# A change to a kernel

A Trainium2 kernel in raw Bass. Each change is traced through the code before it is run; then its result is given, and at the end why.

## The inputs

From the reference program:

~~~python
D_MODEL = 1024
BATCH = 1
SEQ = 512
DEPTH = 1
N_META = 16
BLOCK = 128
META_PAD = BLOCK - N_META
HEAD_DIM = 64
SB_HEADS = (D_MODEL // 2) // HEAD_DIM
RWKV_HEADS = (D_MODEL // 2) // HEAD_DIM
SB_WIDTH = SB_HEADS * HEAD_DIM
RWKV_WIDTH = RWKV_HEADS * HEAD_DIM
MIX_WIDTH = SB_WIDTH + RWKV_WIDTH
D_FF = 2816
W_LORA = 32
A_LORA = 32
G_LORA = 96
N_RWKV_COLS = 3 * RWKV_WIDTH + W_LORA + A_LORA + G_LORA
IN_COLS = 3 * SB_WIDTH + N_RWKV_COLS
RMS_EPS = 1e-6
LNX_EPS = 64e-5
GRID_W = 64
A_HEADS = 4
B_HEADS = 8
NA_ROWS_MAX = 8
NA_COLS = 16
C_HEADS = 8
C_KV_HEADS = 2
WINDOW = 128
T5_BUCKETS = 32
T5_MAX_DIST = 128
N_BRANCH = 3
BRANCH_W = 512
A_COLS = 3 * A_HEADS * 2 * HEAD_DIM
B_COLS = 3 * B_HEADS * HEAD_DIM
C_COLS = (C_HEADS + 2 * C_KV_HEADS) * HEAD_DIM
IN_COLS_2 = A_COLS + B_COLS + C_COLS
EPS = 1e-6
NEG = -1e30
_drawn_inputs = setup_inputs
def setup_inputs(seed=0):
    out = dict(first_inputs(seed))
    for name, value in second_inputs(seed + 1).items():
        if name != "x":
            out[name + "_2"] = value
    return out
def setup_inputs(seed=0):
    import zlib
    import numpy as np
    out = dict(_drawn_inputs(seed))
    spreads = {}
    factors = {'ffn1_norm': 4.651,
     'mix_norm': 2.909,
     'rwkv_w_up': 3.522,
     'rwkv_k_k': 20.167,
     'rwkv_k_a': 2.77,
     'rwkv_lnx_w': 21.291,
     'rwkv_lnx_b': 21.362,
     'ffn2_norm': 6.824,
     'lambda_q2_2': 4.614,
     'lambda_k2_2': 175.288,
     'subln_gain_2': 2.885,
     'sink_logits_2': 66.333,
     'norm_ffn2_2': 3.049}
    for name, (base, spread) in spreads.items():
        noise = np.random.default_rng([zlib.crc32(name.encode()), seed]).standard_normal(out[name].shape)
        drawn = base * np.exp(spread * noise) if base else spread * noise
        out[name] = __import__('jax').numpy.asarray(drawn.astype(out[name].dtype))
    for name, factor in factors.items():
        out[name] = (out[name] * factor).astype(out[name].dtype)
    return out
~~~

## The kernel

This version passes the check below. Parts that the changes do not touch are left out, as marked.

~~~python
import itertools
import math
from contextlib import ExitStack
import numpy as np
import concourse.bass as bass
from concourse import mybir
F32 = mybir.dt.float32
F32R = mybir.dt.float32r
ALU = mybir.AluOpType
ACT = mybir.ActivationFunctionType
AX = mybir.AxisListType
D = 1024
DT = D // 128
NM, SEQ = 16, 512
L = NM + SEQ
HALF = L // 2
DFF = 2816
FT = DFF // 128
HD = 64
# ... lines 20 to 27 left out
TOK = [(0, NM)] + [(NM + 128 * i, 128) for i in range(SEQ // 128)]
FULL, REAL = "all tokens", "real tokens"
NR, NSPLIT = 4, 3
SLOT = 1024
NREL = L + SEQ - 1
FRONT = CH - NM
LP = FRONT + L
VECS = {}
def _vec_columns():
    at = 0
# ... lines 38 to 95 left out
def weight_plan(dram):
# ... lines 97 to 119 left out
    some("w_out_2", DT)
    swiglu("ffn2_gate_2", "ffn2_up_2", "ffn2_down_2")
    return plan
def unit_places(dram):
    return {name: i for i, (name, _) in enumerate(weight_plan(dram))}
SEMAPHORES = (
    ["load", "cst", "eps", "small", "gate_up", "rows", "stored"]
    + [f"x{k}" for k in range(DT)] + [f"w_in{i}" for i in range(NR)]
    + ["w_hi", "w_lo", "w_used",
# ... lines 129 to 139 left out
GOES_ON = {"m1": ("lora", 8), "m2": ("knorm", 5), "gated": ("rkb", 4), "a_z": ("sb_z", 24),
# ... lines 141 to 143 left out
           "yh": ("kroot", 1), "over": ("kn", 1), "srec": ("lw", 0), "nt1": ("ran", 4), "nt2": ("am", 4),
           "fin": ("kp", 4), "a_sum": ("sb_scan", 8), "vr_sum": ("sb_diff", 8),
           "a_y": ("rk", 4), "a_den": ("chi", 4), "a_inv": ("rho", 4), "a_scl": ("bonus", 4),
           "a_nl": ("guard", 1), "vr_inv": ("rec", 1), "yl": ("ends", 4),
           "g_scaled": ("nb", 9), "g_prod": ("xc", 9), "g_sum": ("t1", 9), "m_lo": ("rs", 9),
# ... lines 149 to 153 left out
        self.engine, self.sems, self.passed = engine, sems, {}
    def wait_ge(self, name, value):
        if value > self.passed.get(name, 0):
            self.passed[name] = value
            self.engine.wait_ge(self.sems[name], value + GOES_ON.get(name, ("", 0))[1])
def taken_in_turn(takes, slots):
    at = {}
    for i, (name, _) in enumerate(takes):
        at[name] = (i % slots, takes[i - slots][1] if i >= slots else ("load", 0))
    return at
ROOTS = [2, 4, 5, 8, 7, 10, 11, 12]
FFN = [(FULL, "ffn1_gate", "ffn1_up", "ffn1_down", 0, 0), (REAL, "ffn2_gate", "ffn2_up", "ffn2_down", 2, 2),
       (FULL, "ffn1_gate_2", "ffn1_up_2", "ffn1_down_2", 3, 4),
       (REAL, "ffn2_gate_2", "ffn2_up_2", "ffn2_down_2", 6, 6)]
ROWS_OF_GRID = "all tokens, halves of whole rows"
# ... lines 169 to 177 stand in the diff
def mixer_order(units, engine):
    return [(units[r - late], step) for r in range(len(units) + 5) for late, step in STEPS[engine]
            if 0 <= r - late < len(units)]
def mixer_counts(units):
    count, made = {}, {}
    def event(name, *keys):
        made[name] = made.get(name, 0) + 1
        for key in keys:
            count[name, key] = made[name]
    for u, step in mixer_order(units, "PE"):
        kind, h, i = u
        heads = kind in ("a", "b", "c")
        if step == "scores" and kind == "a":
            event("a_z", (u, 0))
        if step == "scores" and heads:
# ... lines 193 to 197 left out
    for u, step in mixer_order(units, "ACT"):
        kind, h, i = u
# ... lines 200 to 210 left out
        if step == "yh" and kind in ("b", "c") and i == 3:
            event("yh", (4 if kind == "b" else 8) + h)
    for u, step in mixer_order(units, "DVE"):
        kind, h, i = u
        if step == "out" and kind == "a":
            event("a_y", u)
# ... lines 217 to 233 left out
        if step == "yl" and kind in ("b", "c") and i == 3:
            event("yl", (4 if kind == "b" else 8) + h)
    return count
def build(nc, dram, out):
    ctx = ExitStack()
    with ctx:
        S = {name: ctx.enter_context(nc.semaphore("s_" + name)) for name in SEMAPHORES}
        S.update({name: S[old] for name, (old, _) in GOES_ON.items()})
# ... lines 242 to 244 left out
        def place(name, at, *shape, dtype=F32):
            n = -(-int(np.prod(shape)) // 8) * 8
            assert at % 8 == 0 and at + n <= total_cols, (name, at, n, total_cols)
            while name in names:
                name += "_"
            names.add(name)
            t = nc.alloc_sbuf_tensor_at(name, [128, *shape], dtype, offset=base + 4 * at)
            return t[tuple(slice(None) for _ in range(len(shape) + 1))], at + n
        X, at = place("X", 0, DT, L)
        WR, at = place("WR", at, NR, SLOT)
        WH, at = place("WH", at, NSPLIT, SLOT, dtype=F32R)
        WL, at = place("WL", at, NSPLIT, SLOT, dtype=F32R)
        CST, at = place("CST", at, NCONST)
        VEC, at = place("VEC", at, NVEC)
        RT, at = place("RT", at, L)
        TMP, at = place("TMP", at, 4, L)
        SM, at = place("SM", at, 64)
        ENDS, at = place("ENDS", at, 4, 1 + SEQ // CH)
# ... lines 263 to 265 left out
        NHI, at = place("NHI", at, DT, L, dtype=F32R)
        NLO, at = place("NLO", at, DT, L, dtype=F32R)
        FREE = at
        ACC_2, _ = place("ACC_2", total_cols // 8 * 8 - 2 * L, L)
        ACC, _ = place("ACC", (total_cols - L) // 8 * 8, L)
        HH, at = place("HH", FREE, FT, L, dtype=F32R)
        HL, at = place("HL", at, FT, L, dtype=F32R)
        META, at = place("META", at, 2, DT, NM)
        FOLD, at = place("FOLD", at, 24)
        assert at <= total_cols // 8 * 8 - 2 * L
        PS = ctx.enter_context(nc.psum_tensor("PS", [128, 8, 512], F32))
        bias_rows = nc.dram_tensor("bias_rows", [2, 12, NREL], F32).ap()
        Y, KEEP = place("Y", FREE, DT, L)
        QK, at = place("QK", KEEP, 8, L)
        V, at = place("V", at, 5, 512)
        AT_RKV = at
        GAP = AT_RKV - KEEP
        CHANNELS, at = place("CHANNELS", KEEP, GAP + 12 * LP)
        RKV = CHANNELS[:, GAP:].rearrange("p (a n) -> p a n", a=12)
        WA, at = place("WA", at, L)
        XG, AFTER_XG = place("XG", at, L)
        RAW, _ = place("RAW", AFTER_XG, 2, L + 1)
        LORA, _ = place("LORA", AFTER_XG + 4 * L, 2, 512)
        KEEPS, at = place("KEEPS", AT_N, 4, 1344)
        PROD, at = place("PROD", at, 1344)
        RENEW, at = place("RENEW", at, 1344)
        assert at <= FREE
        AFTER, _ = place("AFTER", AFTER_XG, 1792)
        TURNED = [TMP.rearrange("p a n -> p (a n)")[:, 0:1792], AFTER]
        KAPPA, BETA = (CHANNELS[:, 4 * LP * i:4 * LP * (i + 1)].rearrange("p (a n) -> p a n", a=4) for i in range(2))
        LORA_G, at = place("LORA_G", KEEP + 8 * LP, 512)
        ST, at = place("ST", at, 2, 4, HD)
        assert at <= AT_RKV
        BOTH = CHANNELS[:, 0:2 * GAP].rearrange("p (w n) -> p w n", w=2)
        KROOT, _ = place("KROOT", AFTER_XG + 4 * L + 1024, HALF)
        BONUS, AFTER_BONUS = place("BONUS", AFTER_XG, 4, L)
        DEC, at = place("DEC", AT_N, 4, L)
        T, at = place("T", at, 12, L)
        assert at <= FREE
# ... lines 305 to 324 left out
        at = chunk_home(0, AT_N, None)
        at = chunk_home(1, at, None)
        at = chunk_home(2, at, 0)
        assert at <= FREE
        at = chunk_home(3, AFTER_BONUS, 768)
        assert at <= (total_cols - L) // 8 * 8
        RS, SA = (flat_tmp[:, 1536 + 256 * i:1792 + 256 * i].rearrange("p (a n) -> p a n", a=4) for i in range(2))
        STT, _ = place("STT", KEEP + 8 * LP + 1024, 4, HD)
        CEN, at = place("CEN", AFTER_BONUS, 4, L)
        HROOT, _ = place("HROOT", at, 128)
        YHI, _ = place("YHI", KEEP, DT, L, dtype=F32R)
        YLO, _ = place("YLO", AT_RKV, DT, L, dtype=F32R)
        QK2, at = place("QK2", FREE, 22, L)
        VA, at = place("VA", at, 5, 512)
        VB, at = place("VB", at, 5, 512)
        VC, AFTER_V = place("VC", at, 5, 128)
        ROWS, at = place("ROWS", AFTER_V, 2, NREL)
        HOT, at = place("HOT", at, NREL)
        TAB, at = place("TAB", at, 12)
        WIN, at = place("WIN", at, NREL)
        YL, at = place("YL", AFTER_V, 8, SEQ, dtype=F32R)
        VT, _ = place("VT", AFTER_V + 8 * SEQ - 64, 4, L)
        OA, at = place("OA", at, 16, 128)
        VMB, at = place("VMB", at, 6, 128)
        STAT, at = place("STAT", at, 6, 5, 2)
        NSINK, at = place("NSINK", at, NH)
        NORMS, at = place("NORMS", at, 4, 16)
        SQUARED, at = place("SQUARED", at, 128)
        assert at <= total_cols
        flat = TMP.rearrange("p a n -> p (a n)")
# ... lines 355 to 363 stand in the diff
        BIAS, at = place("BIAS", at, 3, 544)
        assert at <= FREE
        SINK = SM[:, 8:16]
        def cst(name, rows=128, cols=128):
            return CST[0:rows, CONSTS[name]:CONSTS[name] + cols]
        def vec(name, i=0, lo=0, hi=128):
            return VEC[lo:hi, VECS[name] + i:VECS[name] + i + 1]
        def pcols(pair, R, lo=0, hi=128):
            return PS[lo:hi, 2 * pair:2 * pair + 2, 0:HALF] if R is FULL else PS[lo:hi, 2 * pair, 0:SEQ]
        def tcols(t, R):
            return t.rearrange("p (a b) -> p a b", a=2) if R is FULL else t[:, NM:L]
        def v2(t):
            return t.rearrange("p (a b) -> p a b", a=2)
        def two(pair):
            return PS[:, 2 * pair:2 * pair + 2, 0:HALF]
        def spans(pair, R):
# ... lines 380 to 383 left out
            return [(PS[:, 2 * pair, 0:SEQ], NM, L)]
# ... lines 385 to 430 left out
        takes += [(("w_out_2", m), ("w_added", DT + m + 1)) for m in range(DT)]
# ... lines 432 to 442 left out
        for m in range(DT):
            takes += [(("g", m, 0), ("g_sum", 2 * m + 1)), (("g", m, 1), ("g_sum", 2 * m + 2)),
                      (("g", m, 2), ("m_lo", m + 1))]
# ... lines 446 to 451 left out
        units = mixer_units()
        count = mixer_counts(units)
        heads_of = [u for u in units if u[0] in ("a", "b", "c")]
        place_of = {u: k for k, u in enumerate(heads_of)}
        def ahead(u, n):
            k = place_of[u] - n
# ... lines 458 to 462 left out
        def pe_product(e, q, pair_name, parts, halves, R, done, ready=None):
            pair, free = pair_of[pair_name]
            q.wait_ge(*free)
            kt, total = 0, sum(n for _, n in parts)
# ... lines 467 to 494 left out
        def pe_spread(e, q, s, R):
            pair, _ = pair_of["root", s]
# ... lines 497 to 502 left out
        def act_root(e, q, s, R):
            pair, _ = pair_of["root", s]
# ... lines 505 to 509 left out
        def act_spread(e, q, s, R):
            pair, _ = pair_of["root", s]
            q.wait_ge("spread", s + 1)
            e.activation(RT[:, NM:L], PS[:, 2 * pair, 0:SEQ], ACT.Copy).then_inc(S["rt"], 1)
            if R is FULL:
                e.activation(RT[:, 0:NM], PS[:, 2 * pair + 1, 0:NM], ACT.Copy).then_inc(S["rt"], 1)
# ... lines 516 to 519 left out
        def act_split(e, q, i):
            if i < len(plan):
                w = plan[i][1].shape[1]
                q.wait_ge(f"w_in{i % NR}", 16 * (i // NR + 1))
                q.wait_ge("w_used", i - NSPLIT + 1)
                e.activation(WH[:, i % NSPLIT, 0:w], WR[:, i % NR, 0:w], ACT.Copy).then_inc(S["w_hi"], 1)
        def dve_split(e, q, i):
            if i < len(plan):
                w = plan[i][1].shape[1]
                q.wait_ge("w_hi", i + 1)
                e.tensor_tensor(WL[:, i % NSPLIT, 0:w], WR[:, i % NR, 0:w],
                                WH[:, i % NSPLIT, 0:w].bitcast(F32), ALU.subtract).then_inc(S["w_lo"], 1)
# ... lines 532 to 539 left out
        def pool_squares(e, q, s, R):
            for k in range(1, DT):
                slot, _ = tmp_of["sq", s, k]
# ... lines 543 to 546 left out
        def act_gained(e, q, gain, k, R):
            hi, x = tcols(NHI[:, k, :], R), tcols(X[:, k, :], R)
            e.activation(hi, x, ACT.Copy, scale=vec(gain, k)).then_inc(S["n_hi"], 1)
        def dve_gained(e, q, ng, gain, k, R):
            hi, lo, x = (tcols(t[:, k, :], R) for t in (NHI, NLO, X))
            q.wait_ge("n_hi", DT * ng + k + 1)
            e.scalar_tensor_tensor(out=lo, in0=x, scalar=vec(gain, k), in1=hi.bitcast(F32), op0=ALU.mult,
                                   op1=ALU.subtract).then_inc(S["n_lo"], 1)
# ... lines 555 to 558 left out
        def act_to_meta(e, q, m):
            e.activation(NHI[:, m, NM:L], X[:, m, NM:L], ACT.Copy, scale=GAINS[:, m:m + 1]).then_inc(S["n_hi"], 1)
# ... lines 561 to 566 left out
            if m == 0:
                q.wait_ge("meta_gain", 1)
                e.activation(NHI[:, :, 0:NM], META[:, 0], ACT.Copy).then_inc(S["meta_hi"], 1)
                e.activation(META[:, 1], X[:, :, 0:NM], ACT.Square).then_inc(S["meta_sq"], 1)
        def dve_to_meta(e, q, m):
# ... lines 572 to 576 left out
            e.scalar_tensor_tensor(out=NLO[:, m, NM:L], in0=X[:, m, NM:L], scalar=GAINS[:, m:m + 1],
                                   in1=NHI[:, m, NM:L].bitcast(F32), op0=ALU.mult, op1=ALU.subtract).then_inc(S["n_lo"], 1)
            if m == 1:
                q.wait_ge("meta_hi", 1)
                e.tensor_tensor(NLO[:, :, 0:NM], META[:, 0], NHI[:, :, 0:NM].bitcast(F32),
                                ALU.subtract).then_inc(S["meta_lo"], 1)
# ... lines 583 to 585 left out
        def pool_to_meta(e, q):
            for k in range(1, DT):
                for s, dst in ((3, ACC), (4, ACC_2)):
                    done = 21 + 2 * k - 4 + s
                    slot, _ = tmp_of["sq", s, k]
# ... lines 591 to 593 left out
        def pe_two_roots(e, q):
            _, free = pair_of["root", 4]
# ... lines 596 to 627 left out
        def act_folded_spread(e, q):
            q.wait_ge("spread", 4)
            e.activation(RT[:, NM:L], PS[:, 2 * TWO_PAIR, 0:SEQ], ACT.Copy).then_inc(S["rt"], 1)
            e.activation(RT[:, 0:NM], PS[:, 2 * TWO_PAIR + 1, 0:NM], ACT.Copy).then_inc(S["rt"], 1)
# ... lines 632 to 639 left out
        def act_old_spread(e, q):
            q.wait_ge("spread", 5)
            e.activation(ACC_2[:, NM:L], PS[:, 2 * pair_of["root", 3][0], 0:SEQ], ACT.Copy).then_inc(S["rt"], 1)
        def pe_ffn(e, q, f):
            R, gate, up, down, ng, s = FFN[f]
            for m in range(FT):
                if m == 0 and f == 2:
                    q.wait_ge("meta_lo", 1)
                pe_product(e, q, ("gate", f, m), [((gate, m), DT)], norm_halves, R, "w_used",
# ... lines 649 to 655 left out
                pe_product(e, q, ("up", f, m), [((up, m), DT)], norm_halves, R, "w_used")
# ... lines 657 to 660 left out
            for m in range(DT):
                pe_product(e, q, ("down", f, m), [((down, m, a), (min(a + SLOT, DFF) - a) // 128) for a in DOWN],
                           lambda k: (HH[:, k, :], HL[:, k, :]), R, "w_used",
                           (lambda k: ("h_lo", FT * f + k + 1)) if m == 0 else None)
        def act_ffn(e, q, f, after):
            R, gate, up, down, ng, s = FFN[f]
            for m in range(FT):
                slot, _ = tmp_of["h", f, m]
                tt = tcols(TMP[:, slot, :], R)
# ... lines 670 to 682 left out
                e.activation(tt, tt, ACT.Silu).then_inc(S["silu"], 1)
                q.wait_ge("h2", FT * f + m + 1)
                e.activation(tcols(HH[:, m, :], R), tt, ACT.Copy).then_inc(S["h_hi"], 1)
# ... lines 686 to 690 left out
        def dve_ffn(e, q, f, after):
            R, gate, up, down, ng, s = FFN[f]
            for m in range(FT):
                slot, free = tmp_of["h", f, m]
                tt = tcols(TMP[:, slot, :], R)
# ... lines 696 to 702 left out
                q.wait_ge("w_used", U[gate, m] + 1)
                q.wait_ge("rt", ROOTS[s])
                q.wait_ge(*free)
                e.tensor_tensor(tt, pcols(pair_of["gate", f, m][0], R), tcols(RT, R),
                                ALU.mult).then_inc(S["scaled"], 1)
                q.wait_ge("silu", done)
                q.wait_ge("w_used", U[up, m] + 1)
                e.tensor_tensor(tt, tt, pcols(pair_of["up", f, m][0], R), ALU.mult).then_inc(S["h1"], 1)
                q.wait_ge("h1", done)
                e.tensor_tensor(tt, tt, tcols(RT, R), ALU.mult).then_inc(S["h2"], 1)
                q.wait_ge("h_hi", done)
                e.tensor_tensor(tcols(HL[:, m, :], R), tt, tcols(HH[:, m, :], R).bitcast(F32),
                                ALU.subtract).then_inc(S["h_lo"], 1)
# ... lines 716 to 719 left out
            for m in range(DT):
                for a in DOWN:
                    dve_split(e, q, U[down, m, a] + 2)
                q.wait_ge("w_used", U[down, m, DOWN[-1]] + 1)
# ... lines 724 to 737 left out
        def pe_values(e, q, name, cols):
            per = SLOT // cols
            taken = [pair_of[name, x] for x in range(3)]
            for _, free in taken:
                q.wait_ge(*free)
            for u in range(DT // per):
# ... lines 744 to 754 left out
                last.then_inc(S["w_used"], 1)
        def act_values(e, q, name, cols, dst, s, done):
            units = DT // (SLOT // cols)
            for u in range(units):
                act_split(e, q, U[name, u] + 2)
            q.wait_ge("w_used", U[name, units - 1] + 1)
            q.wait_ge("rt", ROOTS[s])
            for t, (a, n) in enumerate(TOK):
                pair, _ = pair_of[name, t // 2]
                e.activation(dst[0:n, t, :], PS[0:n, 2 * pair + t % 2, 0:cols], ACT.Copy,
                             scale=RCOL[0:n, t:t + 1]).then_inc(S[done], 1)
        def dve_head(e, q, name, sem, i, dst, by, s):
            q.wait_ge("w_used", U[name] + 1)
# ... lines 768 to 770 left out
        def dve_grid_head(e, q, name, i, at, by):
            pair, _ = pair_of["head", "qk2", i]
            q.wait_ge("w_used", U[name] + 1)
# ... lines 774 to 780 left out
        def pe_project_1(e, q):
            for i, name in enumerate(heads_1):
                pe_product(e, q, ("head", "qk", i), [(name, DT)], norm_halves, FULL, "w_used",
# ... lines 784 to 789 left out
            for i, name in enumerate(shift_1):
                pe_product(e, q, ("shift", i), [(name, DT)], norm_halves, FULL, "w_used")
# ... lines 792 to 801 left out
        def dve_project_1(e, q):
# ... lines 803 to 812 left out
            for i, name in enumerate(shift_1):
# ... lines 814 to 821 left out
                q.wait_ge("w_used", U[name] + 1)
# ... lines 823 to 828 left out
                e.tensor_tensor(TMP[0:rows, slot, :], RAW[0:rows, r, 0:L], RAW[0:rows, r, 1:L + 1],
                                ALU.subtract).then_inc(S["sh_diff"], 1)
# ... lines 831 to 841 left out
        for kind, p in ("z", 0), ("z", 1), ("t", 0), ("z", 2), ("v", 0), ("t", 1), ("z", 3), ("v", 1), ("t", 2), ("v", 2), ("t", 3), ("v", 3):
            parts = {"z": [(x, 0) for x in range(3)], "t": [(x, y) for x in range(2) for y in range(4)], "v": [(0, 0)]}
            sb_order += [(kind, p, x, y) for x, y in parts[kind]]
        def pe_breaking(e, q):
# ... lines 846 to 848 left out
            for kind, p, x, y in sb_order:
# ... lines 850 to 872 left out
                if kind == "v":
                    q.wait_ge("sb_pt", 8 * p + 8)
                    q.wait_ge("sb_copy", p)
                    pieces = [(NM, 0, 0, 0, SEQ)]
                    for j in range(4):
                        pieces += [(127, j + 1, sb_place[j], 128 * j, 128)]
                        if j < 3:
                            pieces += [(128, j + 1, sb_place[j] + 128, 128 * j + 128, SEQ - 128 * j - 128)]
# ... lines 881 to 887 left out
        def act_breaking(e, q):
# ... lines 889 to 891 left out
            for kind, p, x, y in sb_order:
# ... lines 893 to 900 left out
                if kind == "t":
# ... lines 902 to 906 left out
                    e.activation(TURNED[x][0:rows, at:at + w], PS[0:rows, 4 + n % 3, 0:w],
                                 ACT.Copy).then_inc(S["sb_pt"], 1)
        def dve_breaking(e, q):
            q.wait_ge("sb_ends", 5)
            def copied(p):
                q.wait_ge("sb_val", p + 1)
                e.tensor_copy(Y[:, p, NM:L], PS[:, 7, 0:SEQ]).then_inc(S["sb_copy"], 1)
            for h in range(NH):
# ... lines 915 to 922 left out
                e.tensor_tensor(KEEPS[:, h % 4, 0:1343], PROD[:, 1:1344], PROD[:, 0:1343],
                                ALU.subtract).then_inc(S["sb_diff"], 1)
            copied(2)
            copied(3)
        def pool_breaking(e, q):
            q.wait_ge("w_used", U["in_wag", 1] + 1)
# ... lines 929 to 1199 left out
        def act_rwkv(e, q):
            for c, k in mixed_order:
                NB, XC, TU, BCV, LT, PM, VH = chunk_homes[c % 4]
                if k == 1:
                    for g in range(2):
# ... lines 1205 to 1208 left out
                        e.activation(at, PS[:, chunk_bank["tr", c, g][0], 0:512 - 256 * g],
                                     ACT.Copy).then_inc(S["bcv"], 1)
                if k == 2:
                    q.wait_ge("xv", c + 1)
                    q.wait_ge("rs", c - 3)
                    e.activation(VH, four(chunk_bank["xv", c][0]), ACT.Copy).then_inc(S["vh"], 1)
                if 3 <= k < 13 and k % 2 == 1:
                    x = (k - 3) // 2
                    q.wait_ge("half", pm_at[c, x])
                    e.activation(PM, four(chunk_bank["half", c, x][0]), ACT.Copy).then_inc(S["pm"], 1)
                if k == 14:
                    q.wait_ge("solved", c + 1)
                    q.wait_ge("outs", c - 1)
                    e.activation(SA, four(chunk_bank["solve", c][0]), ACT.Copy, scale=-1.0).then_inc(S["sa"], 1)
                if k == 15 and c > 0:
                    t0 = NM + CH * (c - 1)
                    q.wait_ge("outs", c)
                    e.activation(Y[:, 4:8, t0:t0 + CH], four(chunk_bank["outs", c][0]), ACT.Copy).then_inc(S["yb"], 1)
# ... lines 1227 to 1263 left out
                    e.tensor_tensor(STT, four(chunk_bank["update", c][0]), ST[:, c % 2], ALU.add).then_inc(S["grown"], 1)
# ... lines 1265 to 1327 left out
        def act_head_norm(e, q):
# ... lines 1329 to 1333 left out
            for c in range(4):
                e.activation(CEN[:, c, NM:L], PS[:, CEN_BANK[c], :], ACT.Copy, scale=vec("lnx_w", c)).then_inc(S["mean"], 1)
            q.wait_ge("m2", 1)
            e.activation(HROOT, PS[:, SUM_BANK, 0:128], ACT.Sqrt, bias=EPSV[:, 1:2], scale=1.0 / HD).then_inc(S["sdev"], 1)
            for c in range(4):
                q.wait_ge("fin", c + 1)
                e.activation(YHI[:, 4 + c, NM:L], Y[:, 4 + c, NM:L], ACT.Copy).then_inc(S["y_hi"], 1)
        def dve_head_norm(e, q):
# ... lines 1342 to 1344 left out
            for k in range(4):
                e.tensor_copy(YHI[:, k, NM:L], Y[:, k, NM:L]).then_inc(S["y_hi"], 1)
                q.wait_ge("y_hi", k + 1)
                e.tensor_tensor(YLO[:, k, NM:L], Y[:, k, NM:L], YHI[:, k, NM:L].bitcast(F32),
                                ALU.subtract).then_inc(S["y_lo"], 1)
# ... lines 1350 to 1362 left out
            def rest(c):
                q.wait_ge("y_hi", 4 + c + 1)
                e.tensor_tensor(YLO[:, 4 + c, NM:L], Y[:, 4 + c, NM:L], YHI[:, 4 + c, NM:L].bitcast(F32),
                                ALU.subtract).then_inc(S["y_lo"], 1)
# ... lines 1367 to 1374 left out
        def pe_out(e, q, name, halves, ready):
            parted = PARTED if name == "w_out" else 0
            for k in range(4, DT):
                for m in range(parted):
                    last = pe_out_part(e, q, m, k, False)
                    if k == DT - 1:
                        last.then_inc(S["w_used"], 1)
            for m in range(parted, DT):
                pe_product(e, q, (name, m), [((name, m), DT)], halves, REAL, "w_used", ready if m == 0 else None)
# ... lines 1384 to 1390 left out
        def dve_out(e, q, name, gain, ng, first):
            for m in range(DT):
                if name != "w_out" or m > 0:
                    dve_split(e, q, U[name, m] + 2)
                q.wait_ge("w_used", U[name, m] + 1)
                e.tensor_tensor(X[:, m, NM:L], PS[:, out_bank(name, m), 0:SEQ], X[:, m, NM:L],
# ... lines 1397 to 1403 left out
        def pe_project_2(e, q):
            for i, name in enumerate(heads_2):
                pe_product(e, q, ("head", "qk2", i), [(name, DT)], norm_halves,
                           ROWS_OF_GRID if name[0] in ("b_q", "b_k", "b_v") else FULL, "w_used",
# ... lines 1408 to 1435 left out
        def act_project_2(e, q):
            for i, name in enumerate(heads_2):
# ... lines 1438 to 1445 left out
                if i == 20:
                    for t, cols in enumerate(grid_tiles):
# ... lines 1448 to 1452 left out
                        e.activation(dst, PS[0:n, 2 * pair_of["b_t", t // 2][0] + t % 2, :], ACT.Copy).then_inc(S["v_out2"], 1)
# ... lines 1454 to 1456 left out
        def dve_project_2(e, q):
# ... lines 1458 to 1483 left out
            e.scalar_tensor_tensor(out=SM[:, 4:5], in0=SM[:, 3:4], scalar=-lam_init, in1=SM[:, 2:3], op0=ALU.add,
                                   op1=ALU.subtract).then_inc(S["lam"], 1)
            e.tensor_scalar(SM[:, 5:6], vec("subln"), 1.0 - lam_init, None, ALU.mult).then_inc(S["lam"], 1)
        def pool_project_2(e, q):
# ... lines 1488 to 1507 left out
            q.wait_ge("w_used", U["c_v", 0] + 1)
# ... lines 1509 to 1512 left out
            used = s // 2 + 1
            return s % 2, ("hank%d" % (s % 2), 16 * used if s < 4 else 32 + 64 * (used - 2))
        def blocks_of(u):
            kind, h, i = u
            return 4 if kind == "a" else 2 if kind == "b" else min(i + 1, 3) - max(i - 1, 0) + 1
        def p_slot(u):
            return 2 * place_of[u] % 6
        def probs(u, x):
            kind, h, i = u
            if kind == "a":
                return P[:, p_slot(u) + x, :]
            total = NM + 128 * blocks_of(u)
            return P[:, p_slot(u):p_slot(u) + 2, :].rearrange("p a n -> p (a n)")[:, x * total:(x + 1) * total]
        def parts_of(u, x):
            w = 128 * blocks_of(u)
# ... lines 1528 to 1543 stand in the diff
            return NORMS[:, 0, place_of[u]:place_of[u] + 1]
        def window_of(u):
            kind, h, i = u
            if kind == "b":
                return slice(NM + 8 * SEEN[i], NM + 8 * SEEN[i] + 256)
            return slice(NM + 128 * max(i - 1, 0), NM + 128 * (min(i + 1, 3) + 1))
        def halves_of_heads(p):
            return [slice(HD * x, HD * x + HD) for x in range(2)]
        def value_tile(u, x, y):
            kind, h, i = u
            if kind == "c":
                g = h // 2
                return VC[:, 1 + max(i - 1, 0) + y, HD * g:HD * g + HD]
            cols = slice(128 * h + HD * x, 128 * h + HD * x + HD)
            if i in (0, 3):
                return VB[:, 1 + (2 if i == 3 else 0) + y, cols]
            return VBO[:, i - 1 + y, cols]
        def pe_mixers(e, q):
# ... lines 1562 to 1564 left out
            for u, step in mixer_order(units, "PE"):
                kind, h, i = u
                heads = kind in ("a", "b", "c")
                if step == "turn" and heads:
                    slot, n = p_slot(u), blocks_of(u)
                    q.wait_ge("a_scl", count["a_scl", u])
                    q.wait_ge("a_pt", 2 * place_of[u])
# ... lines 1572 to 1586 left out
                if step == "values" and heads:
                    slot, n, o = place_of[u] % 2, blocks_of(u), out_of(u)
                    q.wait_ge("a_pt", count["a_pt", u])
# ... lines 1590 to 1605 left out
                if step == "scores" and heads:
                    banks = score_banks(u)
                    if kind == "a":
                        for half in range(2):
                            cols = slice(half * HALF, (half + 1) * HALF)
                            if ahead(u, 1):
                                done = "a_sum" if half else "a_min"
                                q.wait_ge(done, count[done, (ahead(u, 1), 1)])
# ... lines 1614 to 1619 left out
                    else:
                        before = ahead(u, 1 if ahead(u, 2)[0] == "a" and ahead(u, 1)[0] == "a" else 2)
                        q.wait_ge("a_sum", count["a_sum", (before, 1)])
# ... lines 1623 to 1628 left out
        def act_mixers(e, q):
            for u, step in mixer_order(units, "ACT"):
                kind, h, i = u
                heads = kind in ("a", "b", "c")
                if step == "pt" and heads:
                    slot, n = place_of[u] % 2, blocks_of(u)
                    q.wait_ge("a_turn", count["a_turn", u])
                    if ahead(u, 2):
                        q.wait_ge("a_val", count["a_val", ahead(u, 2)])
                    if kind == "c":
                        wide = PT[:, slot, 0:768].rearrange("p (x n) -> p x n", x=2)[:, :, 0:128 * n]
                        e.activation(wide, PS[:, 4:6, 0:128 * n], ACT.Copy).then_inc(S["a_pt"], 1)
                    else:
                        e.activation(PT[:, slot, 0:512], PS[:, 4, :], ACT.Copy).then_inc(S["a_pt"], 1)
                    meta = NM if kind == "a" else 2 * NM
                    q.wait_ge("pad", 2)
                    e.activation(PT[0:meta, slot, 768:896], PS[0:meta, 5, 384:512], ACT.Copy).then_inc(S["a_pt"], 1)
                if step == "exp" and heads:
                    for x in range(2):
                        p = probs(u, x)
                        q.wait_ge("a_sum", count["a_sum", (u, x)])
                        into = l_first(u) if kind == "a" and x == 0 else stat(u, 2, x)
                        e.activation(p, p, ACT.Exp, bias=stat(u, 0, x), scale=-1.0, accum_out=into).then_inc(S["a_exp"], 1)
                    if kind == "c":
                        q.wait_ge("a_sink", count["a_sink", u])
                        e.activation(stat(u, 3, 0, 2), stat(u, 3, 0, 2), ACT.Exp).then_inc(S["a_sexp"], 1)
                if step == "square" and kind == "a":
                    k = place_of[u]
                    q.wait_ge("a_y", count["a_y", u])
                    if ahead(u, 1):
                        q.wait_ge("a_sq", count["a_sq", ahead(u, 1)])
                    e.activation(SQUARED, OA[:, k, :], ACT.Square, accum_out=NORMS[:, 1, k:k + 1]).then_inc(S["a_sq"], 1)
                if step == "yh" and kind in ("b", "c") and i == 3:
# ... lines 1662 to 1670 stand in the diff
            q.wait_ge("a_z", count["a_z", (u, 0 if kind == "a" else 1)])
            if ahead(u, 3):
                q.wait_ge("a_turn", count["a_turn", ahead(u, 3)])
            if kind == "a":
                strip, loaded = strip_of(u)
                q.wait_ge(*loaded)
                for half in range(2):
                    cols = slice(half * HALF, (half + 1) * HALF)
                    bias = backwards(strip, 527 + 128 * i - half * HALF, [(1, HALF)])
                    q.wait_ge("a_z", count["a_z", (u, half)])
                    for x in range(2):
                        if half:
                            q.wait_ge("a_min", count["a_min", (u, x)])
                        e.tensor_tensor_reduce(P[:, slot + x, cols], PS[:, 2 * half + x, 0:HALF], bias, -1.0,
                                               stat(u, 1, x) if half else -3 * NEG, ALU.add, ALU.min,
# ... lines 1686 to 1693 left out
            if kind == "c":
# ... lines 1695 to 1705 left out
                for x in range(2):
                    q.wait_ge("a_min", count["a_min", (u, x)])
# ... lines 1708 to 1711 left out
                q.wait_ge("a_sum", count["a_sum", (u, 1)])
                e.tensor_tensor(stat(u, 3, 0, 2), stat(u, 0, 0, 2), SINK[:, 2 * h:2 * h + 2],
                                ALU.add).then_inc(S["a_sink"], 1)
        def dve_mixers(e, q):
# ... lines 1716 to 1718 left out
            for u, step in mixer_order(units, "DVE"):
                kind, h, i = u
                heads = kind in ("a", "b", "c")
                if step == "out" and kind == "a":
                    q.wait_ge("a_val", count["a_val", u])
                    e.tensor_copy(OA[:, place_of[u], :], out_of(u)).then_inc(S["a_y"], 1)
                if step == "soft" and heads:
                    dve_soft(e, q, u)
                if step == "join" and kind == "a":
                    slot = p_slot(u)
                    q.wait_ge("a_exp", count["a_exp", (u, 1)])
                    e.reciprocal(stat(u, 4, 1), stat(u, 2, 1)).then_inc(S["a_inv"], 1)
                    q.wait_ge("lam", 4)
                    q.wait_ge("a_inv", count["a_inv", u])
                    e.scalar_tensor_tensor(out=stat(u, 3, 1), in0=stat(u, 4, 1), scalar=SM[:, 4:5], in1=l_first(u),
                                           op0=ALU.mult, op1=ALU.mult).then_inc(S["a_nl"], 1)
                    q.wait_ge("a_nl", count["a_nl", u])
                    e.scalar_tensor_tensor(out=P[:, slot, :], in0=P[:, slot + 1, :], scalar=stat(u, 3, 1),
                                           in1=P[:, slot, :], op0=ALU.mult, op1=ALU.add).then_inc(S["a_scl"], 1)
                if step == "join" and kind in ("b", "c"):
                    q.wait_ge("a_exp", count["a_exp", (u, 1)])
                    if kind == "c":
                        q.wait_ge("a_sexp", count["a_sexp", u])
                        e.tensor_tensor(stat(u, 2, 0, 2), stat(u, 2, 0, 2), stat(u, 3, 0, 2),
                                        ALU.add).then_inc(S["a_den"], 1)
                        q.wait_ge("a_den", count["a_den", u])
                    e.reciprocal(stat(u, 4, 0, 2), stat(u, 2, 0, 2)).then_inc(S["a_inv"], 1)
                    q.wait_ge("a_inv", count["a_inv", u])
                    for x in range(2):
                        e.tensor_scalar(probs(u, x), probs(u, x), stat(u, 4, x), None, ALU.mult).then_inc(S["a_scl"], 1)
                if step == "yl" and kind in ("b", "c") and i == 3:
                    k = (4 if kind == "b" else 8) + h
# ... lines 1751 to 1761 stand in the diff
            if s >= 2:
                before = ("a", s - 2, 3) if s < 6 else ("c", s - 6, 3)
                q.wait_ge("a_sum", count["a_sum", (before, 1)])
            pieces = [(0, h, 0, [[1, 912]], 0, 912)] if kind == "a" else []
            for x in range(0 if kind == "a" else 2):
                pieces += [(1, 4 + 2 * h + x, 256, [[1, 384]], 448 * x, 384),
                           (0, 4 + 2 * h + x, 512, [[128, 4], [1, NM]], 448 * x + 384, 4 * NM)]
            for row, head, first, dims, at, n in pieces:
                src = bass.AP(tensor=bias_rows.tensor, offset=(row * 12 + head) * NREL + first, ap=[[1, 128]] + dims)
                dst = HANK[:, s % 2, at:at + n]
                if len(dims) == 2:
                    dst = dst.rearrange("p (a b) -> p a b", b=dims[1][1])
                e.dma_start(dst, src).then_inc(S["hank%d" % (s % 2)], 16)
        def sync_bias(e, q, b):
            if b >= 3:
                q.wait_ge("a_sum", count["a_sum", (("b", (b - 3) // 4, (b - 3) % 4), 1)])
            slot = BIAS[:, b % 3, 0:1]
            windows = bass.AP(tensor=slot.tensor, offset=slot.offset, ap=[list(slot.ap[0]), [288, 2], [1, 256]])
            e.dma_start(windows, dram["rpb_windows"][b // 4, b % 4]).then_inc(S["rpb%d" % (b % 3)], 16)
        def sync_mixers(e, q):
            q.wait_ge("w_used", U["c_v", 0] + 1)
            q.wait_ge("rows", 16)
            for h in range(2):
                sync_strip(e, q, "a", h)
            for b in range(3):
                sync_bias(e, q, b)
            for kind, h in (("a", 2), ("a", 3), ("c", 0), ("c", 1)):
# ... lines 1789 to 1796 stand in the diff
            for m in range(DT):
                for j, b in enumerate(BRANCHES):
                    t = 3 * m + j
                    if t == 2:
                        q.wait_ge("yl", 8)
                        for h in range(4):
                            q.wait_ge("f_scl", h + 1)
                            for y in range(4):
                                last = e.transpose(late_bank(h)[:, 128 * y:128 * y + 128], OA[:, 4 * h + y, :], cst("ident"))
                            last.then_inc(S["a_turn"], 1)
                    pe_product(e, q, ("g_gate", t), [(("w_gate_2", b * DT + m), DT)], norm_halves, REAL, "w_used",
# ... lines 1808 to 1814 stand in the diff
                act_gained(e, q, "norm_mix_2", k, REAL)
            q.wait_ge("vr_sum", 2)
            e.activation(NORMS[:, 2, :], NORMS[:, 2, :], ACT.Sqrt, scale=1.0 / 128).then_inc(S["vr_root"], 1)
            for m in range(DT):
                for j, b in enumerate(BRANCHES):
                    t, (slot, _) = 3 * m + j, tmp_of["g", m, j]
                    tt = TMP[:, slot, 0:SEQ]
                    act_split(e, q, U["w_gate_2", b * DT + m] + 2)
                    if t == 2:
                        for h in range(4):
                            q.wait_ge("a_turn", 48 + h + 1)
                            e.activation(YH[:, h, :], late_bank(h), ACT.Copy, scale=SM[:, 5:6]).then_inc(S["yh"], 1)
                    act_split(e, q, U["w_branch_2", b * DT + m] + 2)
                    q.wait_ge("g_scaled", t + 1)
                    e.activation(tt, tt, ACT.Sigmoid).then_inc(S["g_sig"], 1)
                q.wait_ge("g_sum", 2 * m + 2)
                e.activation(MH[:, m, :], tt, ACT.Copy).then_inc(S["m_hi"], 1)
        def dve_gates(e, q):
# ... lines 1833 to 1839 left out
            for m in range(DT):
                for j, b in enumerate(BRANCHES):
                    t, (slot, free) = 3 * m + j, tmp_of["g", m, j]
                    tt = TMP[:, slot, 0:SEQ]
                    gate, branch = U["w_gate_2", b * DT + m], U["w_branch_2", b * DT + m]
                    dve_split(e, q, gate + 2)
                    if t == 2:
                        for h in range(4):
                            q.wait_ge("yh", 8 + h + 1)
                            e.scalar_tensor_tensor(out=YL[:, h, :], in0=late_bank(h), scalar=SM[:, 5:6],
                                                   in1=YH[:, h, :].bitcast(F32), op0=ALU.mult,
                                                   op1=ALU.subtract).then_inc(S["yl"], 1)
# ... lines 1852 to 1855 left out
                        q.wait_ge("vr_inv", 1)
                        for h in range(4):
                            oa, by = OA[:, 4 * h:4 * h + 4, :], NORMS[:, 3, 4 * h:4 * h + 4]
                            by = bass.AP(tensor=by.tensor, offset=by.offset, ap=[list(by.ap[0]), [1, 4], [0, 128]])
                            e.tensor_tensor(oa, oa, by, ALU.mult).then_inc(S["f_scl"], 1)
                    q.wait_ge("w_used", gate + 1)
                    q.wait_ge(*free)
                    e.tensor_tensor(tt, PS[:, 2 * pair_of["g_gate", t][0], 0:SEQ], RT[:, NM:L],
                                    ALU.mult).then_inc(S["g_scaled"], 1)
                    q.wait_ge("g_sig", t + 1)
                    q.wait_ge("w_used", branch + 1)
                    e.tensor_tensor(tt, tt, PS[:, 2 * pair_of["g_branch", t][0], 0:SEQ],
                                    ALU.mult).then_inc(S["g_prod"], 1)
                    if j > 0:
                        q.wait_ge("g_prod", t + 1)
# ... lines 1871 to 1877 stand in the diff
                view = plan[i][1]
                e.dma_start(WR[:, i % NR, 0:view.shape[1]], view).then_inc(S["w_in%d" % (i % NR)], 16)
        def sync_program(e):
            q = Waits(e, S)
            for k in range(DT):
                e.dma_start(X[:, k, NM:L], dram["x_real"][:, k, :]).then_inc(S["x%d" % k], 16)
                if k < 2:
                    sync_weights(e, q, k, k + 1)
            e.dma_start(CST[:, :], dram["consts"]).then_inc(S["cst"], 16)
            before_mixers = U["c_v", 0] + NSPLIT + NR
            sync_weights(e, q, 2, before_mixers)
            sync_mixers(e, q)
            sync_weights(e, q, before_mixers, len(plan))
            for k in range(DT):
                q.wait_ge("normed", DT + k + 1)
# ... lines 1893 to 1913 left out
        def scalar_program(e):
# ... lines 1915 to 1943 left out
            act_out(e, q, "w_out_2", "norm_ffn2_2", 6, DT)
            act_ffn(e, q, 3, lambda m: act_square(e, q, 7, m, REAL))
            act_root(e, q, 7, REAL)
            act_spread(e, q, 7, REAL)
        def tensor_program(e):
            q = Waits(e, S)
            q.wait_ge("load", 32)
            q.wait_ge("cst", 16)
            pe_ffn(e, q, 0)
            pe_project_1(e, q)
            pe_breaking(e, q)
            pe_prepare(e, q)
            pe_rwkv(e, q)
            pe_head_norm(e, q)
            pe_out(e, q, "w_out", lambda k: (YHI[:, k, :], YLO[:, k, :]), lambda k: ("y_lo", k + 1))
            pe_ffn(e, q, 1)
            pe_ffn(e, q, 2)
# ... lines 1961 to 1967 stand in the diff
            q = Waits(e, S)
            q.wait_ge("load", 32)
            e.memset(EPSV[:, 0:1], EPS).then_inc(S["eps"], 1)
            e.memset(EPSV[:, 1:2], LNX_EPS).then_inc(S["eps"], 1)
            for k in range(DT):
                q.wait_ge("x%d" % k, 16)
                if 0 < k < 3:
                    dve_split(e, q, k - 1)
                dve_gained(e, q, 0, "ffn1_norm", k, FULL)
            q.wait_ge("cst", 16)
            dve_ffn(e, q, 0, lambda m: dve_gained(e, q, 1, "mix_norm", m, FULL))
            dve_project_1(e, q)
            dve_breaking(e, q)
            dve_prepare(e, q)
            dve_rwkv(e, q)
# ... lines 1983 to 1992 left out
            dve_out(e, q, "w_out_2", "norm_ffn2_2", 6, DT)
# ... lines 1994 to 2011 left out
def layout(i):
# ... lines 2013 to 2035 left out
    for name, key in [("ffn1_gate", "ffn1_w_gate"), ("ffn1_up", "ffn1_w_up"), ("ffn1_down", "ffn1_w_down"),
                      ("ffn2_gate", "ffn2_w_gate"), ("ffn2_up", "ffn2_w_up"), ("ffn2_down", "ffn2_w_down"),
                      ("w_out", "w_out"), ("ffn1_down_2", "w_ffn1_out_2"), ("ffn2_down_2", "w_ffn2_out_2"),
                      ("w_out_2", "w_out_2")]:
# ... lines 2040 to 2050 left out
    for n, at in (("a", 0), ("b", 1536)):
# ... lines 2052 to 2063 left out
    for p, g, q, x in itertools.product(range(4), range(4), range(128), range(2)):
        c, r = 16 * g + q // 8, q % 8
        first = min(max(c - 8, 0), 48)
        at = 8 * (first - SEEN[g])
# ... lines 2068 to 2070 left out
def kernel(**inputs):
# ... lines 2072 to 2076 left out
    out = nc.dram_tensor("out", [128, DT, SEQ], F32, kind="ExternalOutput").ap()
# ... lines 2078 to 2080 left out
    return y.transpose(2, 1, 0).reshape(1, SEQ, D)
~~~

## The check

Each version is built for the chip and then run in the instruction-level simulator with its race detector on. The run must end, and the outputs must be finite and agree with the reference within bounds. A version can fail by a data race, a semaphore race, a deadlock, NaN or inf, wrong values, a read of memory that it has not written, or a refusal by the build. The simulator fills memory that was never written with NaN and refuses most reads of bytes that still belong to an earlier tile.

## Change 1, to the kernel above

~~~diff
--- before.py
+++ after.py
@@ -169,9 +169,9 @@
 DOWN = list(range(0, DFF, SLOT))
 def mixer_units():
     units = [("a", h, i) for h in range(4) for i in range(4)]
-    for p in range(4):
-        units += [("b", p, g) for g in range(4)]
-    return units + [("c", p, i) for p in range(4) for i in range(4)]
+    for p, i in itertools.product(range(4), range(4)):
+        units += [("b", p, i), ("c", p, i)]
+    return units
 STEPS = {"PE": [(3, "turn"), (4, "values"), (0, "scores")],
          "ACT": [(3, "pt"), (1, "exp"), (5, "square"), (5, "yh")],
          "DVE": [(5, "out"), (1, "soft"), (2, "join"), (5, "yl")]}
@@ -355,9 +355,11 @@
         VBO = flat[:, 0:1536].rearrange("p (a n) -> p a n", a=3)
         YH, at = place("YH", FREE, 12, SEQ, dtype=F32R)
         MH, at = place("MH", at, DT, SEQ, dtype=F32R)
-        ML, at = place("ML", at, DT, SEQ, dtype=F32R)
-        YL_C, at = place("YL_C", at, 4, SEQ, dtype=F32R)
-        assert at <= AFTER_V
+        ML_FIRST, _ = place("ML_FIRST", at, 2, SEQ, dtype=F32R)
+        YL_C, at = place("YL_C", FREE + 22 * L, 4, SEQ, dtype=F32R)
+        ML_REST, at = place("ML_REST", at, DT - 2, SEQ, dtype=F32R)
+        ML = [ML_FIRST[:, m, :] if m < 2 else ML_REST[:, m - 2, :] for m in range(DT)]
+        assert at <= AFTER_V - 640
         P, at = place("P", AT_N, 6, L)
         PT, at = place("PT", at, 2, 896)
         HANK, at = place("HANK", at, 2, 912)
@@ -1528,16 +1530,18 @@
             return (slice(0, w), slice(w, w + NM)) if x == 0 else (slice(NM, NM + w), slice(0, NM))
         def score_banks(u):
             return [0, 1] if u[0] == "a" else [2 * (place_of[u] % 2) + x for x in range(2)]
+        def out_bank_of(kind):
+            return PS[:, 6 if kind == "b" else 7, :]
         def out_of(u):
             kind, h, i = u
-            return PS[:, 6 + place_of[u] % 2, 0:128] if kind == "a" else PS[:, 6 + h % 2, 128 * i:128 * i + 128]
+            return PS[:, 6 + place_of[u] % 2, 0:128] if kind == "a" else out_bank_of(kind)[:, 128 * i:128 * i + 128]
         def out_free(u):
             kind, h, i = u
             if kind == "a":
                 return ("a_y", count["a_y", ahead(u, 2)] if ahead(u, 2) else 0)
-            if kind == "b" and h < 2:
-                return ("a_y", 15 + h)
-            return ("yl", count["yl", (4 if kind == "b" else 8) + h - 2])
+            if h == 0:
+                return ("a_y", 15 if kind == "b" else 16)
+            return ("yl", count["yl", (4 if kind == "b" else 8) + h - 1])
         def stat(u, field, x, n=1):
             return STAT[:, place_of[u] % 6, field, x:x + n]
         def l_first(u):
@@ -1662,9 +1666,9 @@
                     q.wait_ge("a_val", count["a_val", u])
                     if kind == "b":
                         e.activation(YH[:, 4 + h, :].rearrange("p (r c) -> p c r", r=8),
-                                     PS[:, 6 + h % 2, :].rearrange("p (c r) -> p c r", r=8), ACT.Copy).then_inc(S["yh"], 1)
+                                     out_bank_of(kind).rearrange("p (c r) -> p c r", r=8), ACT.Copy).then_inc(S["yh"], 1)
                     else:
-                        e.activation(YH[:, 8 + h, :], PS[:, 6 + h % 2, :], ACT.Copy).then_inc(S["yh"], 1)
+                        e.activation(YH[:, 8 + h, :], out_bank_of(kind), ACT.Copy).then_inc(S["yh"], 1)
         def dve_soft(e, q, u):
             kind, h, i = u
             banks, slot = score_banks(u), p_slot(u)
@@ -1751,11 +1755,11 @@
                     q.wait_ge("yh", count["yh", k])
                     if kind == "b":
                         e.tensor_tensor(YL[:, k, :].rearrange("p (r c) -> p c r", r=8),
-                                        PS[:, 6 + h % 2, :].rearrange("p (c r) -> p c r", r=8),
+                                        out_bank_of(kind).rearrange("p (c r) -> p c r", r=8),
                                         YH[:, k, :].bitcast(F32).rearrange("p (r c) -> p c r", r=8),
                                         ALU.subtract).then_inc(S["yl"], 1)
                     else:
-                        e.tensor_tensor(YL_C[:, h, :], PS[:, 6 + h % 2, :], YH[:, k, :].bitcast(F32),
+                        e.tensor_tensor(YL_C[:, h, :], out_bank_of(kind), YH[:, k, :].bitcast(F32),
                                         ALU.subtract).then_inc(S["yl"], 1)
         def sync_strip(e, q, kind, h):
             s = h if kind == "a" else 4 + h
@@ -1789,8 +1793,8 @@
                 sync_strip(e, q, kind, h)
             for b in range(3, 16):
                 sync_bias(e, q, b)
-            for h in range(2, 4):
-                sync_strip(e, q, "c", h)
+                if b in (6, 10):
+                    sync_strip(e, q, "c", 2 if b == 6 else 3)
         def late_bank(h):
             return PS[:, 2 * h + 1, :]
         def pe_gates(e, q):
@@ -1808,7 +1812,7 @@
                                (lambda k: ("n_lo", 5 * DT + k + 1)) if t == 0 else None)
                     pe_product(e, q, ("g_branch", t), [(("w_branch_2", b * DT + m), 4)],
                                lambda k, b=b: (YH[:, 4 * b + k, :], YL_C[:, k, :] if b == 2 else YL[:, 4 * b + k, :]), REAL,
-                               "w_used", (lambda k, j=j: ("yl", 4 * j + k + 1)) if m == 0 else None)
+                               "w_used", (lambda k, b=b: ("yl", count["yl", 4 * b + k] if b else 9 + k)) if m == 0 else None)
         def act_gates(e, q):
             q.wait_ge("a_val", 48)
             for k in range(DT):
@@ -1871,7 +1875,7 @@
                         q.wait_ge("g_sum", 2 * m + j - 1)
                         e.tensor_tensor(tt, tt, TMP[:, tmp_of["g", m, j - 1][0], 0:SEQ], ALU.add).then_inc(S["g_sum"], 1)
                 q.wait_ge("m_hi", m + 1)
-                e.tensor_tensor(ML[:, m, :], tt, MH[:, m, :].bitcast(F32), ALU.subtract).then_inc(S["m_lo"], 1)
+                e.tensor_tensor(ML[m], tt, MH[:, m, :].bitcast(F32), ALU.subtract).then_inc(S["m_lo"], 1)
         def sync_weights(e, q, first, end):
             for i in range(first, min(end, len(plan))):
                 q.wait_ge("w_lo", i - NR + 1)
@@ -1961,7 +1965,7 @@
             pe_project_2(e, q)
             pe_mixers(e, q)
             pe_gates(e, q)
-            pe_out(e, q, "w_out_2", lambda k: (MH[:, k, :], ML[:, k, :]), lambda k: ("m_lo", k + 1))
+            pe_out(e, q, "w_out_2", lambda k: (MH[:, k, :], ML[k]), lambda k: ("m_lo", k + 1))
             pe_ffn(e, q, 3)
             pe_final(e, q, 7)
         def vector_program(e):
~~~

### Trace

1. The diff, hunk by hunk.
   - `mixer_units`: places 16 to 47 become b00, c00, b01, c01, and so on.
   - `ML` splits into `ML_FIRST` and `ML_REST`; `YL_C` moves; the assert tightens.
   - `out_bank_of`: b uses PSUM bank 6, c bank 7. `out_free` takes new values.
   - The `yh` and `yl` steps read through `out_bank_of`.
   - `sync_mixers`: strips c2 and c3 follow biases 6 and 10.
   - `pe_gates`: the `yl` wait uses `count`.
   - `dve_gates` and `pe_out` use `ML[m]`.

2. Space, in columns from FREE. `QK2` covers 0 to 11616 (22*528), `VA` to 14176, `VB` to 16736, `VC` to 17376 = AFTER_V. `YH` covers 0 to 6144, `MH` to 10240, `ML_FIRST` to 11264. `YL_C` covers 11616 to 13664 and `ML_REST` 13664 to 16736. The assert compares 16736 with 17376 - 640 = 16736 and holds. All offsets are multiples of 8, and no two of the new late buffers overlap.

3. Does `YL_C` overwrite live data? It lies over `VA`, whereas the old position, 14336, lay in `VB`. `value_tile` gives b units `VB` or `VBO` and c units `VC`, so `VA` serves the a units. The last a unit is place 15, whose values PE issues at r=19. The first `YL_C` write is for c03, place 23, at r=28; it waits on `yh`, and that ACT step waits on `a_val` of place 23. Matmuls complete in program order, as the Trainium skill's TensorE page states. The write is ordered.

4. `YH` rows over `QK2`. Row 8+h is now written while later b and c units remain. Row 8 is 4096 to 4608 (tiles 7, 8), row 9 ends at 5120 (tile 9), row 10 at 5632 (tile 10), row 11 at 6144 (tile 11). The list `heads_2` is left out. With eight a tiles first, tiles 8 to 11 are either four b_q tiles or b q/k pairs of heads 0 and 1.
   - Under the first layout, row 8+h touches only b tiles up to head h. Place 23 ends c head 0, after b03 at place 22; place 31 ends c head 1, after b13 at place 30; head 3 ends at 47, after 46.
   - Under the second, row 9 touches head 0 only, and row 11 head 1.
   
   ACT waits for `a_val` of that c unit, which follows the b head's scores on PE. Rows 4 to 7 touch tiles 3 to 7, a's tiles. No live tile is shown overwritten; the exact table is not printed.

5. Score banks. For place 16, `ahead(u,2)` and `ahead(u,1)` are both a, so PE waits for place 15. For place 17 (c00) the previous unit is b, so the distance is 2: again place 15, the last a user of banks 2 and 3. Place 18 waits for 16, which had banks 0 and 1. Place 47 waits for 45. Each bank pair is drained by its `a_sum` before reuse.

6. Output banks. The last a units are place 14 in bank 6 and place 15 in bank 7. `out_free` gives b head 0 `a_y` 15 and c head 0 `a_y` 16, matching. For h≥1 the wait is the `yl` of the same kind's previous head. DVE order makes `yl` b0=1, c0=2, b1=3, c1=4, up to b3=7, c3=8. Place 24 (b10) writes bank 6 after `yl` 1, and place 25 writes bank 7 after `yl` 2. `yl` itself waits on `yh`, so ACT's read also precedes. ACT's `yh` for place 22 waits for `a_val` of 22, and PE's next write, place 23, goes to bank 7. The PSUM collision rule is met.

7. Can the new `yl` wait deadlock? values(24) is at PE r=28. yl(22) is at DVE r=27 after soft(26) and join(25); soft(26) needs scores(26), PE r=26. yh(22) is at ACT r=27 after pt(24), needing turn(24) at PE r=27, and exp(26), needing the earlier soft(26). turn(24) needs `a_scl` of 24, DVE r=26. All precede PE r=28. For c, values(25) at r=29 needs yl(23) at r=28, by the same pattern. No cycle.

8. P, PT and STAT go by place: slots modulo 3, 2 and 6. Their waits use `ahead` or `2 * place_of[u]`, so they follow the new list. A c unit fills at most 2*400=800 of 1056 columns in its two P rows. PT for c writes `128 * n` columns per half, while b writes 512; each sits behind `a_val` of `ahead(u, 2)`.

9. Strips. c0 and c1 are issued before bias 3 and wait for a23 and a33, so c00 at place 17 can be served. Bias 6 waits for b03, then strip c2 for c03 (place 23); its first reader is c20, place 33. Bias 7, queued behind it, is needed at place 30. Bias 10 waits for b13, then strip c3 for c13 (31); its reader is place 41, and bias 11 is needed at 38. Slots s%2 hand c0 to c2 and c1 to c3 after the last read. Counts 96 and 160 on each `hank` match four copies per c strip. No semaphore mixes two open uses.

10. Gates. The old waits were 4*j+k+1, so j=2 gave 9+k for the a branch; the new expression keeps 9+k for b=0. For b=1 the waits are 1,3,5,7; for b=2 they are 2,4,6,8, each matching the row's write. `Waits` may skip the lower ones because 7 was already passed. Late bank 7 is written only after `yl` 8. Bank 6 formerly ended with c2 at `yl` 7 and now ends with b3 at `yl` 7; bank 7 ends at 8 either way, so any hidden pair-free constant on those counts still covers the last reader.

11. `ML` writes. Rows 0 and 1 fall on old `QK2`, rows 2 to 7 on the tail of `VA` and `VB`. DVE reaches them after gate products counted on `w_used`, which PE completes after all mixer reads. `VBO` in TMP is now read as late as place 44, and the same `w_used` wait precedes the first gate write to TMP. `ML[m]` is a two-dimensional view with the old shape, legal for the same engines, and `pe_out` keeps `m_lo` k+1.

12. Weighing. No suspicion reached a failure. The riskiest new access is the early `YH` row 8+h over `QK2` tiles 7 to 11, closed by the `a_val` wait together with the b head ending one place before its c head; only the unseen tile table leaves doubt. The expected result is a pass.

Verdict before the run: it passes the check (chance of passing: 85 in 100).

### Result

The version passed the check. It also gave the right result on a Trainium2 chip.

## Why change 1 passed

A near version failed with a data race:

~~~text
RaceCondition: Single-core race (core 0)
WRITE(YL_C_131) without proper synchronization with prior op READ(VB_114) which is PE instruction #13632, but this WRITE is only synchronized with PE instructions through #13630.
Prior Instruction I-18826 :  PE Matmult out=[dt.float32@PS_set+3072:[[4096, 64], [1, 128]]] in=[dt.float32@PT_133_set:[[1792, 128], [1, 128]], dt.float32@VB_114_set+640:[[2560, 128], [1, 64]]] start_tensor_calc=False stop_tensor_calc=False tile_size=(128, 64) tile_position=(0, 0) 
[cut]
~~~

From that version to this one:

~~~diff
--- before.py
+++ after.py
@@ -356,7 +356,9 @@
         YH, at = place("YH", FREE, 12, SEQ, dtype=F32R)
         MH, at = place("MH", at, DT, SEQ, dtype=F32R)
-        ML, at = place("ML", at, DT, SEQ, dtype=F32R)
-        YL_C, at = place("YL_C", at, 4, SEQ, dtype=F32R)
-        assert at <= AFTER_V
+        ML_FIRST, _ = place("ML_FIRST", at, 2, SEQ, dtype=F32R)
+        YL_C, at = place("YL_C", FREE + 22 * L, 4, SEQ, dtype=F32R)
+        ML_REST, at = place("ML_REST", at, DT - 2, SEQ, dtype=F32R)
+        ML = [ML_FIRST[:, m, :] if m < 2 else ML_REST[:, m - 2, :] for m in range(DT)]
+        assert at <= AFTER_V - 640
         P, at = place("P", AT_N, 6, L)
         PT, at = place("PT", at, 2, 896)
@@ -1874,5 +1876,5 @@
                         e.tensor_tensor(tt, tt, TMP[:, tmp_of["g", m, j - 1][0], 0:SEQ], ALU.add).then_inc(S["g_sum"], 1)
                 q.wait_ge("m_hi", m + 1)
-                e.tensor_tensor(ML[:, m, :], tt, MH[:, m, :].bitcast(F32), ALU.subtract).then_inc(S["m_lo"], 1)
+                e.tensor_tensor(ML[m], tt, MH[:, m, :].bitcast(F32), ALU.subtract).then_inc(S["m_lo"], 1)
         def sync_weights(e, q, first, end):
             for i in range(first, min(end, len(plan))):
@@ -1964,5 +1966,5 @@
             pe_mixers(e, q)
             pe_gates(e, q)
-            pe_out(e, q, "w_out_2", lambda k: (MH[:, k, :], ML[:, k, :]), lambda k: ("m_lo", k + 1))
+            pe_out(e, q, "w_out_2", lambda k: (MH[:, k, :], ML[k]), lambda k: ("m_lo", k + 1))
             pe_ffn(e, q, 3)
             pe_final(e, q, 7)
~~~

The easiest place to break was the home of `YL_C`. With b and c units interleaved, the c head 0 subtraction runs while later b heads still need `VB`. In columns from `FREE`, `VB` is 14176 to 16736. The near version put `YL_C` at 14336, so row 0 covered 14336 to 14848.

Its message names the read: output `PS_set+3072` is bank 6, column 0, and `VB_114_set+640` is tile 1, column 128. That is unit b, h=1, i=0, at place 24, reading 14816 to 14880. The last 32 columns of row 0 overlap it. The write for c head 0 waits through `yh` for the values of place 23. PE reads for place 24 come later, which agrees with synchronization only through #13630 against #13632. The message does not name the write's row; row 0 is likely.

The line `YL_C, at = place("YL_C", FREE + 22 * L, 4, SEQ, dtype=F32R)` puts it at 11616 to 13664, inside `VA`. The printed `value_tile` lines give b and c units other tensors. `ML_REST` takes the rest up to 16736, but is written only in the gates, after the mixers. The earlier kernel ran every b unit before any c unit, and that order protected its `YL_C` over `VB`. The deciding rule, that a write overlapping another engine's earlier read must be synchronized with that read, comes from the message.

The trace in hindsight. Steps 2 and 3 decided it: they placed the old `YL_C` in `VB`, the new one in `VA`, and tied its first write to place 23. Step 3 did not spell out that the old home would race with place 24; the near version's run shows that.

That `VA` serves only the a units rested on left-out value lines. Step 4 rested on two guessed orders of `heads_2`, and step 10 on the unprinted pair-free constants. The pass settles that none of these fails the check, without showing which tile order holds. The chip run gave the right result, reported separately from the simulator pass.

To carry over. When a loop order is interleaved, recompute the column ranges of every buffer laid over an older one, row by row, and check that the first write of each row now waits for the last read of the older buffer that overlaps that row, since the old order may have been the only protection.
